# A change to a kernel

A Trainium2 kernel in raw Bass. Each change is traced through the code before it is run; then its result is given, and at the end why.

## The inputs

From the reference program:

~~~python
D_MODEL = 1024
BATCH = 1
SEQ = 256
DEPTH = 2
CHUNK = 64
EPS = 1e-6
GMLP_BLOCK = 128
A_HEADS = 4
A_WIDTH = D_MODEL // 2
A_HEAD_DIM = A_WIDTH // A_HEADS
POOL_WINDOWS = (2, 4, 8, 16)
B_GROUPS = len(POOL_WINDOWS)
B_WIDTH = D_MODEL // 2
B_GROUP_DIM = B_WIDTH // B_GROUPS
AB_IN_WIDTH = 2 * A_WIDTH + B_WIDTH
AB_OUT_WIDTH = A_WIDTH + B_WIDTH
RWKV_HEAD_DIM = 64
RWKV_HEADS = D_MODEL // RWKV_HEAD_DIM
DECAY_RANK = max(32, round(1.8 * D_MODEL ** 0.5 / 32) * 32)
AAA_RANK = max(32, round(1.8 * D_MODEL ** 0.5 / 32) * 32)
MV_RANK = max(32, round(1.3 * D_MODEL ** 0.5 / 32) * 32)
GATE_RANK = max(32, round(0.6 * D_MODEL ** 0.8 / 32) * 32)
GN_EPS = 64e-5
FFN_HIDDEN = ((8 * D_MODEL // 3 + 255) // 256) * 256
N_EVEN = (DEPTH + 1) // 2
N_ODD = DEPTH // 2
DEPTH_2 = 1
CONV_DIM = 1024
CONV_KERNEL = 31
N_HEADS = 8
QK_NOPE_DIM = 128
QK_ROPE_DIM = 64
V_HEAD_DIM = 128
Q_LORA_RANK = 384
KV_LORA_RANK = 256
ROPE_THETA = 10000.0
Q_BLOCK = 128
N_BRANCHES = 2
def setup_inputs(seed=0):
    out = dict(first_inputs(seed))
    for name, value in second_inputs(seed + 1).items():
        if name != "x":
            out[name + "_2"] = value
    return out
def setup_inputs(seed=0):
    import zlib
    import numpy as np
    out = dict(_drawn_inputs(seed))
    spreads = {}
    factors = {'ffn_norm': 2.889,
     'final_norm': 2.98,
     'sgu_gain': 6.13,
     'rwkv_w1': 8.0,
     'rwkv_w2': 8.0,
     'rwkv_a0': 3.2,
     'rwkv_a1': 3.386,
     'rwkv_a2': 3.439,
     'rwkv_k_k': 3.658,
     'rwkv_ln_w': 3.125,
     'rwkv_ln_b': 6.662,
     'b_ada_2': 3.875,
     'g_pre_mix_2': 7.677,
     'g_post_mix_2': 28.172,
     'g_pre_mlp_2': 24.687,
     'g_post_mlp_2': 30.048,
     'conv_b_2': 64.0,
     'conv_norm_g_2': 44.976,
     'conv_norm_b_2': 200.0,
     'q_norm_g_2': 8.0,
     'kv_norm_g_2': 8.0}
    for name, (base, spread) in spreads.items():
        noise = np.random.default_rng([zlib.crc32(name.encode()), seed]).standard_normal(out[name].shape)
        drawn = base * np.exp(spread * noise) if base else spread * noise
        out[name] = __import__('jax').numpy.asarray(drawn.astype(out[name].dtype))
    for name, factor in factors.items():
        out[name] = (out[name] * factor).astype(out[name].dtype)
    return out
~~~

## The kernel

This version passes the check below. Parts that the changes do not touch are left out, as marked.

~~~python
from contextlib import ExitStack
import numpy as np
import concourse.bass as bass
from concourse import mybir
F32 = mybir.dt.float32
F32R = mybir.dt.float32r
I32 = mybir.dt.int32
ACT = mybir.ActivationFunctionType
ALU = mybir.AluOpType
AX_X = mybir.AxisListType.X
P = 128
D = 1024
SEQ = 256
NT = SEQ // P
KT = D // P
EPS = 1e-6
GN_EPS = 64e-5
FFN = 2816
FC = 256
NFFN = FFN // FC
# ... lines 21 to 25 left out
HD = 64
CH = 64
# ... lines 28 to 30 left out
NOPE, ROPE, VD = 128, 64, 128
QL, KL = 384, 256
CK = 31
SLOT = 2048
# ... lines 35 to 87 left out
SHARED = {
    "ff_act": (("ffn0.act", 22), ("ffn1.act", 22), ("mlp.act", 16)),
    "ff_mT": (("ffn0.mT", 11), ("ffn1.mT", 11), ("mlp.mT", 16)),
    "ff_h": (("ffn0.h", 11), ("ffn1.h", 11), ("mlp.h", 16)),
    "ff_gh": (("ffn0.gh", 11), ("ffn1.gh", 11), ("mlp.gh", 16)),
    "ff_gl": (("ffn0.gl", 11), ("ffn1.gl", 11), ("mlp.gl", 16)),
    "dma_1": (("conv_rows", 16), ("wkv.a0", 128), ("fin_vec", 16)),
    "dma_2": (("more_masks", 16), ("wkv.a1", 128), ("post_vec", 32)),
# ... lines 96 to 109 stand in the diff
    "pe_10": (("rank_T", 4), ("at.s", 8)),
    "pe_11": (("logit", 8), ("at.T", 8)),
    "pe_12": (("cum", 1), ("conv_mm", 8)),
    "pe_18": (("ffn0.out", 3), ("ffn1.out", 3), ("ukv.k", 1), ("out.t", 4), ("mlp.out", 3)),
# ... lines 114 to 201 left out
def B(name):
    return BASE.get(name, 0)
IN_ORDER = (1, 2, 0)
OUT_ORDER = ((1, 1), (0, 1), (0, 0), (1, 0))
O_ORDER = ((0, 0), (1, 0), (0, 1), (1, 1))
class Plan:
    def __init__(self):
        self.uses, self.loads, self.next = [0, 0, 0], [0, 0, 0], 2
        self.order, self.at = [], {}
        self.spared = [0, 0, 0]
    def block(self, name, width=SLOT, dmas=1, slot=None, spare=False):
# ... lines 213 to 215 left out
        self.at[name] = (s, self.uses[s], self.loads[s], width)
# ... lines 217 to 220 left out
        self.at[name] = (list(self.uses), list(self.loads))
# ... lines 222 to 265 left out
def build(nc, A, masks_d, pool_d, out):
    plan = make_plan()
    ctx = ExitStack()
    with ctx:
        def sb(name, shape, dt=F32):
            return ctx.enter_context(nc.sbuf_tensor(name, shape, dt))
        sems = {}
        def S(name):
            name = HOME.get(name, name)
            if name not in sems:
                sems[name] = ctx.enter_context(nc.semaphore(name.replace(".", "_")))
            return sems[name]
# ... lines 278 to 285 left out
        xl, xl_plain = rounded("xl", [P, KT, SEQ])
        gh, gh_plain = rounded("gh", [P, 2, SEQ])
        gl, gl_plain = rounded("gl", [P, 2, SEQ])
        wide = sb("wide", [P, 11 * 2048])
# ... lines 290 to 296 left out
        side = sb("side", [P, D])
# ... lines 298 to 300 left out
        ones = sb("ones", [P, P])
# ... lines 302 to 307 left out
        ps = ctx.enter_context(nc.psum_tensor("ps", [P, 8, 512], F32))
        def W(i, off=0, n=2048):
            return wide[:, i * 2048 + off:i * 2048 + off + n]
        def W3(i, a, off=0, n=2048):
            return W(i, off, n).rearrange("p (a b) -> p a b", a=a)
        ident = masks[:, 0:P]
# ... lines 314 to 337 left out
        ccol, unused, first = sm(8), sm(1), sm(1)
        modc = sm(48)
        left, left_eps = sm(4), sm(4)
        sc1, sc2 = sm(8), sm(8)
# ... lines 342 to 400 left out
        block = ctx.enter_context(nc.Block())
        @block.sync
        def _(sp):
# ... lines 404 to 489 left out
            def load_ffn(l):
                uses, _ = plan.at[f"ffn{l}"]
                gate, up, down = A["ffn_w_gate"][l], A["ffn_w_up"][l], A["ffn_w_down"][l]
                def load_gu(c):
                    n0 = c * FC if isinstance(c, int) else sp.snap(c * FC)
# ... lines 495 to 519 left out
            def load_mlp():
                uses, _ = plan.at["mlp"]
                up, down = A["w_mlp_in_2"][0], A["w_mlp_out_2"][0]
                def load_up(s, c, use):
                    n0 = c * FC if isinstance(c, int) else sp.snap(c * FC)
# ... lines 525 to 551 left out
            sp.dma_start(W(6, 256, D)[0:CK, :], A["conv_w_2"][0]).then_inc(S("conv_rows"), 16)
            sp.dma_start(W3(4, 4, 0, 512), A["sgu_w_s"][0].rearrange("h i j -> i h j")).then_inc(S("sgu_w"), 16)
            sp.dma_start(W(4, 1536, 512), A["sgu_gain"][0].partition_broadcast(P)).then_inc(S("sgu_gain"), 16)
            load_block(plan.order[4])
            sp.dma_start(W3(4, 4, 1024, 512), A["pool_w"][0].rearrange("g c d -> c g d")).then_inc(S("mixw"), 16)
# ... lines 557 to 559 left out
            sp.dma_start(ccol, A["c_2"][0].rearrange("(p k) -> p k", k=KT)).then_inc(S("c_loaded"), 16)
            sp.dma_start(posi[:, :], A["positions_2"][0].rearrange("(t p) -> p t", p=P), allow_slow_non_contiguous=True).then_inc(S("pos"), 16)
            for name in plan.order[6:]:
                if name in ("ffn0", "ffn1"):
                    load_ffn(int(name[3]))
                elif name == "mlp":
# ... lines 566 to 568 left out
            for t in range(NT):
                for c in range(2):
                    sp.wait_ge(S("post2.add"), B("post2.add") + 2 * t + c + 1)
# ... lines 572 to 580 stand in the diff
            pool.wait_ge(S("ones"), B("ones") + 1)
            nc.gpsimd.memset(lowr[64:65, 0:2 * SEQ], 1.0).then_inc(S("lowr_one"), 1)
# ... lines 583 to 586 left out
            pool.wait_ge(S("near_unit"), B("near_unit") + 1)
            pool.wait_ge(S("wst"), B("wst") + 1)
# ... lines 589 to 600 stand in the diff
                return ap.rearrange("p (h c) -> p h c", c=HD)
            tmps = WKV_TMP(W, raw, xh_plain)
            def near_rows(g):
                blocks = tmps[g]["xt"].rearrange("p (y u b c) -> p y u b c", y=2, u=4, b=4)
                pairs = tmps[g]["xt"].rearrange("p (u n) -> p u n", u=8)
                rows = NEAR_ROWS(W, g // 2).rearrange("p (y g u c) -> p y g u c", y=2, g=2, u=4)[:, :, g % 2]
# ... lines 607 to 609 left out
                nc.gpsimd.tensor_tensor(rows, blocks[:, :, :, 0, :], blocks[:, :, :, 1, :], ALU.add).then_inc(S("near_rows"), 1)
            for hh in range(2):
                o, n0 = slice(512 * hh, 512 * hh + 512), B("fold") + 4 * hh
                for t in range(NT):
                    b0 = t * RH + 8 * hh
                    nc.gpsimd.tensor_tensor(by_head(BTERM(W, side, gh_plain, gl_plain, hh, t)), by_head(vv[:, t, o]),
                                            bon[:, b0:b0 + 8].unsqueeze(2).to_broadcast([P, 8, HD]), ALU.mult).then_inc(S("fold"), 1)
                pool.wait_ge(S("ln_vec"), B("ln_vec") + 32)
                for t in range(NT):
                    bt = BTERM(W, side, gh_plain, gl_plain, hh, t)
                    pool.wait_ge(S("fold"), n0 + 1 + t)
# ... lines 621 to 626 left out
            for hh in range(2):
                o, n0 = slice(512 * hh, 512 * hh + 512), B("fold") + 8 + 4 * hh
# ... lines 629 to 631 left out
                for t in range(NT):
                    bt = BTERM(W, side, gh_plain, gl_plain, hh, t)
                    pool.wait_ge(S("fold"), n0)
                    nc.gpsimd.tensor_tensor(bt, bt, GATE(xl_plain, hh, t), ALU.mult).then_inc(S("fold"), 1)
                for t in range(NT):
                    gate = GATE(xl_plain, hh, t)
                    pool.wait_ge(S("fold"), n0 + 1 + t)
                    nc.gpsimd.tensor_tensor(gate, gate, LN(wh_plain)[:, o], ALU.mult).then_inc(S("fold"), 1)
# ... lines 640 to 652 stand in the diff
                pe.matmul(o, lh, rh, start=start, stop=False)
# ... lines 654 to 657 left out
            def spin(bank, n):
                for _ in range(n):
                    pe.matmul(ps[:, bank, 0:P], ident, ident, start=True, stop=True)
            def arrive(name):
                s, use, _, _ = plan.at[name]
# ... lines 663 to 676 left out
            def linear(what, xname, n_chunks, xcount=0, n=512, free=None, after=None, by_tile=False, c0=0):
                for c in range(c0, n_chunks):
                    if free:
                        free(c)
                    o = [ps[:, 2 * t + c if by_tile else 2 * (c % 2) + t, 0:n] for t in range(NT)]
                    for k in range(2):
                        s = arrive((what, c, k))
                        if c == 0:
                            pe.wait_ge(S(xname), B(xname) + xcount + 4 * (k + 1))
                        half(s, range(4 * k, 4 * k + 4), o, n, k == 0, k == 1).then_inc(w_used[s], 1)
                        if after and (c, k) in after:
                            after[c, k]()
# ... lines 689 to 730 left out
            def ffn_loop(l, added):
                f = f"ffn{l}"
                uses, _ = plan.at[f]
                def gu_half(k, c, b):
                    pe.wait_ge(lo_ready[k], uses[k] + c + 1)
                    pe.wait_ge(lo_ready[k], uses[k] + 1)
                    m = half(k, range(4 * k, 4 * k + 4), [ps[:, b, :], ps[:, b + 1, :]], 512, k == 0, k == 1)
                    m.then_inc(w_used[k], 1)
                def body(i, first, before_last=False):
                    if not first:
                        pe.wait_ge(S(f + ".h"), B(f + ".h") + i + 1)
                    gu_half(0, i + 1, 4)
                    pe.wait_ge(S(f + ".h"), B(f + ".h") + i + 1)
                    pe.wait_ge(S(f + ".h"), B(f + ".h") + 1)
                    hidden_transposes(f)
                    gu_half(1, i + 1, 4)
                    pe.wait_ge(S(f + ".gl"), B(f + ".gl") + i + 1)
                    pe.wait_ge(lo_ready[2], uses[2] + i + 1)
                    pe.wait_ge(lo_ready[2], uses[2] + 1)
                    down_part(2, 0, first)
                    if before_last:
                        pe.wait_ge(S(f + ".h"), B(f + ".h") + i + 2)
                        hidden_transposes(f)
                    down_part(2, 1, first).then_inc(w_used[2], 1)
                pe.wait_ge(S(f + ".xl"), B(f + ".xl") + 4)
                pe.wait_ge(lo_ready[0], uses[0] + 1)
                m = half(0, range(0, 2), [ps[:, 0, :], ps[:, 1, :]], 512, True, False)
                pe.wait_ge(S(added), B(added) + 4)
                raw_transposes(f, (2, 3))
                m = half(0, range(2, 4), [ps[:, 0, :], ps[:, 1, :]], 512, False, False, 2)
                m.then_inc(w_used[0], 1)
                pe.wait_ge(S(f + ".xl"), B(f + ".xl") + 8)
                gu_half(1, 0, 0)
                body(0, True)
                with pe.Fori(1, NFFN - 2) as i:
                    body(i, False)
                body(NFFN - 2, False, True)
                pe.wait_ge(S(f + ".gl"), B(f + ".gl") + NFFN)
                pe.wait_ge(lo_ready[0], uses[0] + NFFN + 1)
                last_down(f)
# ... lines 771 to 806 left out
                def body(c, s_next, use_next):
                    pe.wait_ge(S("mlp.act"), B("mlp.act") + c)
                    pe.wait_ge(S("mlp.act"), B("mlp.act") + 1)
                    up_turned(s_next, use_next)
                    down(c)
# ... lines 812 to 1179 left out
            def next_state(hh, c):
# ... lines 1181 to 1184 left out
                for j in range(4):
                    for e in range(2):
                        rows, o = slice(64 * e, 64 * e + 64), slice(256 * hh + j * HD, 256 * hh + (j + 1) * HD)
                        m = pe.matmul(ps[rows, b, j * HD:(j + 1) * HD], f[rows, o], src[rows, o], start=True, stop=True)
                m.then_inc(S("state_F"), 1)
            def from_states(hh, t):
                pe.wait_ge(S("wkv.done"), B("wkv.done") + 2 * hh + t + 1)
                pe.wait_ge(S("state"), B("state") + 2 * hh + t + 1)
                for j in range(4):
                    for p in range(1 - t, 2):
                        src = WKV_S(W, side, 2 * t + p)
                        for e in range(2):
                            rows, o = slice(64 * e, 64 * e + 64), slice(256 * hh + j * HD, 256 * hh + (j + 1) * HD)
# ... lines 1198 to 1268 left out
            pe.wait_ge(S("mix1.add"), B("mix1.add") + 2)
# ... lines 1270 to 1296 stand in the diff
                arrive(("glu", 0, 1))
# ... lines 1298 to 1304 left out
            def glu_free(c):
                if c >= 2:
# ... lines 1307 to 1314 stand in the diff
                            m = turn(ps[:, 4 + c, j * SEQ + t * P:j * SEQ + (t + 1) * P],
# ... lines 1316 to 1322 stand in the diff
                for k in range(2):
                    s = arrive(("lat", n, k))
                    half(s, range(4 * k, 4 * k + 4), o, nw, k == 0, k == 1).then_inc(w_used[s], 1)
                    if (n, k) == (0, 0):
                        turn_u(3)()
            lat = W(3, 0, 2 * 704).rearrange("p (t n) -> p t n", t=NT)
            def turn_latents():
                pe.wait_ge(S("lat_n"), B("lat_n") + 4)
                pe.wait_ge(S("u_put"), B("u_put") + 4)
# ... lines 1332 to 1403 left out
            def scores(j):
                if j:
                    pe.wait_ge(S("at.sc"), B("at.sc") + 4 * j)
                for t in range(NT):
# ... lines 1408 to 1411 left out
                    for e in range(2):
                        rows = slice(64 * e, 64 * e + 64)
# ... lines 1414 to 1520 left out
        def _(act):
            n_chain = [0]
            def link(ins):
                ins.then_inc(S("act_chain"), 1)
                n_chain[0] += 1
                act.wait_ge(S("act_chain"), B("act_chain") + n_chain[0])
# ... lines 1527 to 1533 left out
            def split(*names):
                for name in names:
                    s, use, loaded, width = plan.at[name]
                    split_hi(s, use, loaded, width)
# ... lines 1538 to 1589 left out
            def ffn_loop(f, uses, loads, per, fn, before_gh=None, after_gh=None, after_first=None):
                def gu(k, c):
                    split_hi(k, uses[k] + c, loads[k] + per[k] * c + per[k])
                def body(i, last):
                    if last:
                        split_hi(0, uses[0] + NFFN, loads[0] + per[0] * NFFN + per[2])
                    else:
                        gu(0, i + 1)
                    act.wait_ge(w_used[1], uses[1] + i + 1)
                    if not isinstance(i, int):
                        act.wait_ge(S(f + ".h"), B(f + ".h") + i)
                        act.wait_ge(S(f + ".h"), B(f + ".h") + 1)
                    elif i > 0:
                        act.wait_ge(S(f + ".h"), B(f + ".h") + i)
                    for t in range(NT):
                        act.activation(silu[:, t, :], ps[:, FFN_BANK(i) + t, 0:FC], fn, scale=nrs[f][:, t:t + 1]).then_inc(S(f + ".act"), 1)
                    if not last:
                        gu(1, i + 1)
                    elif before_gh:
                        before_gh()
                    act.wait_ge(S(f + ".mT"), B(f + ".mT") + i + 1)
                    if not last:
                        act.wait_ge(w_used[2], uses[2] + i)
                    act.wait_ge(S(f + ".mT"), B(f + ".mT") + 1)
                    act.activation((xh if last else gh)[:, 0:2, :], ps[:, 6, :].rearrange("p (a n) -> p a n", a=2), ACT.Copy).then_inc(S(f + ".gh"), 1)
                    if not last:
                        split_hi(2, uses[2] + i, loads[2] + per[2] * i + per[2])
                    elif after_gh:
                        after_gh()
                for n in range(3):
                    body(n, False)
                    if after_first:
                        after_first(n)
                with act.Fori(3, NFFN - 1) as i:
                    body(i, False)
                body(NFFN - 1, True)
            def mlp_loop():
                uses, loads = plan.at["mlp"]
                free = [n - m for n, m in zip(uses, plan.spared)]
# ... lines 1629 to 1646 left out
                def body(c, s, use):
                    last = isinstance(c, int) and c == NMLP - 1
                    act.wait_ge(w_used[s], free[s] + use + 1)
                    act.wait_ge(w_used[s], free[s] + 1)
                    act.wait_ge(S("mlp.h"), B("mlp.h") + c)
                    act.wait_ge(S("mlp.h"), B("mlp.h") + 1)
                    act.activation(silu[:, :, :], ps[:, 4 + s, :].rearrange("p (a n) -> p a n", a=2), ACT.Relu).then_inc(S("mlp.act"), 1)
                    if last:
                        split_hi(0, uses[0] + NMLP // 2, loads[0] + 16 * (NMLP // 2) + 16)
                    elif not isinstance(c, int):
                        up(s, use + 1)
                    act.wait_ge(S("mlp.h"), B("mlp.h") + c + 1)
                    act.wait_ge(S("mlp.h"), B("mlp.h") + 1)
                    if not last:
                        act.wait_ge(w_used[2], free[2] + c)
                    act.activation((xh if last else gh)[:, 0:2, :], hmid[:, :, :], ACT.Copy).then_inc(S("mlp.gh"), 1)
                    if not last:
                        split_hi(2, uses[2] + c, loads[2] + 16 * c + 16, spared=plan.spared[2])
# ... lines 1665 to 1677 left out
            s0, _, loaded, _ = plan.at["ab_in", 1, 0]
# ... lines 1679 to 1687 left out
            s1, _, loaded, _ = plan.at["ab_in", 1, 1]
# ... lines 1689 to 1699 left out
            for t in range(NT):
                act.activation(za[:, t, AW:D], ps[:, t, :], ACT.Gelu, scale=nrs["mix0"][:, t:t + 1]).then_inc(S("v_ready"), 1)
# ... lines 1702 to 1706 left out
            for t in range(NT):
                act.activation(zb[:, t, :], ps[:, 2 + t, :], ACT.Copy, scale=nrs["mix0"][:, t:t + 1]).then_inc(S("zb_ready"), 1)
            split(("ab_in", 0, 1), ("ab_out", 1, 1), ("ab_out", 0, 1))
            used(act, ("ab_in", 0, 0))
            for b in range(2):
                act.wait_ge(S("yb_T"), B("yb_T") + b + 1)
                for j in range(2):
                    kt = 2 * b + j
                    act.activation(xh[:, kt, :], ps[:, 6 + b, j * SEQ:(j + 1) * SEQ], ACT.Identity,
                                   scale=col("pool_scale", kt)).then_inc(S("ab.yh"), 1)
            used(act, ("ab_in", 0, 1))
            for t in range(NT):
                act.activation(za[:, t, 0:AW], ps[:, t, :], ACT.Gelu, scale=nrs["mix0"][:, t:t + 1]).then_inc(S("u_ready"), 1)
            split(("ab_out", 0, 0))
            for b in range(2):
                act.wait_ge(S("ya_T"), B("ya_T") + b + 1)
# ... lines 1723 to 1725 left out
            u_, l_ = plan.at["ffn0"]
            split_hi(0, u_[0], l_[0] + 32)
            split_hi(1, u_[1], l_[1] + 32)
            norm_hi("ffn0", "ffn_norm", 0, kps=(0, 1))
# ... lines 1730 to 1737 stand in the diff
                if n == 2:
                    return
                w, i, a, b = ((rank_wa, 1, 0, RANK), (rank_wa, 4, RANK, 2 * RANK))[n]
                for kt in range(KT):
                    m = act.activation(w[1][:, kt, a:b], w[0][:, kt, a:b], ACT.Copy, scale=col("rwkv_mu", i * KT + kt))
# ... lines 1743 to 1747 left out
            ffn_loop("ffn0", u_, l_, (32, 32, 16), ACT.Silu, lambda: split(("k", 0, 0)), first_k_block, ranks_by_mix)
            for t in range(NT):
                act.wait_ge(S("ffn0.add"), B("ffn0.add") + 2 * (t + 1))
# ... lines 1751 to 1756 stand in the diff
                    kt = 4 * k + j
                    act.activation(hT_of["mix1"][:, kt, t * P:(t + 1) * P], turned("mix1", t, k)[:, j, :], ACT.Identity,
                                   scale=col("mix_norm", KT + kt)).then_inc(S("mix1.hA"), 1)
# ... lines 1760 to 1818 left out
            def decay_exps(n):
                buf = DECAY_BUF[n % 2]
# ... lines 1821 to 1828 left out
            for n in range(2 * NT):
                buf = DECAY_BUF[n % 2]
# ... lines 1831 to 1841 left out
            def bank(g, i):
# ... lines 1843 to 1940 left out
            for t in range(NT):
# ... lines 1942 to 1954 stand in the diff
            norm_std("ffn1", "mix1.add", 4)
            act.wait_ge(S("ffn1.rs"), B("ffn1.rs") + 1)
            def late_vectors(n):
                if n == 0:
                    act.dma_start(W(8, 0, D), A["final_norm"].partition_broadcast(P)).then_inc(S("fin_vec"), 16)
                    act.dma_start(W(6, 0, D), A["g_post_mix_2"][0].partition_broadcast(P)).then_inc(S("post_vec"), 16)
                    act.dma_start(W(6, D, D), A["g_post_mlp_2"][0].partition_broadcast(P)).then_inc(S("post_vec"), 16)
            def second_glu_block():
                sqrt_table()
                s, use, loaded, _ = plan.at["glu", 0, 1]
                act.wait_ge(raw_loaded[s], loaded)
                act.wait_ge(w_used[s], use)
                act.activation(wh[:, s, 0:1024], raw[:, s, 0:1024], ACT.Copy).then_inc(S("glu.half"), 1)
                act.activation(wh[:, s, 1024:SLOT], raw[:, s, 1024:SLOT], ACT.Copy).then_inc(hi_ready[s], 1)
            ffn_loop("ffn1", u_, l_, (32, 32, 16), ACT.Silu, lambda: split(("glu", 0, 0)), second_glu_block, late_vectors)
            for t in range(NT):
                act.wait_ge(S("ffn1.add"), B("ffn1.add") + 2 * (t + 1))
# ... lines 1972 to 1980 left out
            act.wait_ge(S("modc"), B("modc") + 1)
# ... lines 1982 to 1998 left out
            def u_put(c):
# ... lines 2000 to 2041 left out
            gates = wide[:, 6 * 2048:8 * 2048].rearrange("p (t n) -> p t n", t=NT)
# ... lines 2043 to 2163 left out
            u_, l_ = plan.at["mlp"]
# ... lines 2165 to 2210 left out
        def _(v):
            n_chain = [0]
            def link(ins):
                ins.then_inc(S("dve_chain"), 1)
                n_chain[0] += 1
                v.wait_ge(S("dve_chain"), B("dve_chain") + n_chain[0])
# ... lines 2217 to 2221 left out
            def split(*names):
                for name in names:
                    s, use, _, width = plan.at[name]
                    split_lo(s, use, width)
            def spare_lo(n):
                s, use, _, _ = plan.at["out", n, 1]
# ... lines 2228 to 2259 left out
            def modulated(name, t, k, scale, shift):
                v.wait_ge(S(name + ".T"), B(name + ".T") + 2 * t + k + 1)
                for j in range(4):
                    kt = 4 * k + j
# ... lines 2264 to 2274 stand in the diff
            def copy_lo(name, banks, kps=range(4)):
                for kp, b in enumerate(banks):
# ... lines 2277 to 2282 left out
            def down_done(f, uses, t, c):
                if (t, c) == (NT - 1, 1):
                    v.wait_ge(w_used[0], uses[0] + NFFN + 1)
# ... lines 2286 to 2291 left out
            def add_linear(lin, name, c, k=1):
                used(v, (lin, c, k))
# ... lines 2294 to 2320 stand in the diff
                    if not last:
                        ada(ride[0])
                        split_lo(1, uses[1] + i + 1)
                        ada(ride[1])
# ... lines 2325 to 2332 stand in the diff
                    if not last:
# ... lines 2334 to 2347 stand in the diff
                def rows_body(c):
# ... lines 2349 to 2357 left out
                    v.wait_ge(S("mlp.gh"), B("mlp.gh") + c + 1)
# ... lines 2359 to 2362 left out
                def body(c, s, use):
                    last = isinstance(c, int) and c == NMLP - 1
                    v.wait_ge(S("mlp.act"), B("mlp.act") + c + 1)
                    v.wait_ge(S("mlp.act"), B("mlp.act") + 1)
                    v.wait_ge(S("mlp.gl"), B("mlp.gl") + c)
                    v.wait_ge(S("mlp.gl"), B("mlp.gl") + 1)
                    v.tensor_tensor(hmid[:, :, :], silu[:, :, :], silu[:, :, :], ALU.mult).then_inc(S("mlp.h"), 1)
                    if last:
                        split_lo(0, uses[0] + NMLP // 2)
                    elif not isinstance(c, int):
                        split_lo(s, uses[s] + use + 1)
                    v.wait_ge(S("mlp.gh"), B("mlp.gh") + c + 1)
                    v.wait_ge(S("mlp.gh"), B("mlp.gh") + 1)
                    hi, lo = (xh, xl) if last else (gh, gl)
                    v.tensor_tensor(lo[:, 0:2, :], hmid[:, :, :], f32(hi[:, 0:2, :]), ALU.subtract).then_inc(S("mlp.gl"), 1)
                    if not last:
                        split_lo(2, uses[2] + c)
# ... lines 2380 to 2399 left out
            s1, use1, _, _ = plan.at["ab_in", 1, 1]
# ... lines 2401 to 2435 left out
            for t in range(NT):
                v.wait_ge(S("u_ready"), B("u_ready") + t + 1)
                v.wait_ge(S("spatial"), B("spatial") + t + 1)
# ... lines 2439 to 2449 left out
            split_lo(0, plan.at["ffn0"][0][0])
            add_linear("ab_out", "mix0.add", 0, 0)
            split_lo(1, plan.at["ffn0"][0][1])
            norm_lo("ffn0", "ffn_norm", 0, kps=(0, 1))
            add_linear("ab_out", "mix0.add", 1, 0)
            norm_lo("ffn0", "ffn_norm", 0, kps=(2, 3))
# ... lines 2456 to 2462 stand in the diff
                v.wait_ge(S("mix1.T"), B("mix1.T") + 2 * t + k + 1)
# ... lines 2464 to 2474 left out
            for t, c in ((0, 0), (0, 1), (1, 0)):
                add_down("ffn0", u_, t, c)
# ... lines 2477 to 2482 stand in the diff
            gained_turn(1, 1)
# ... lines 2484 to 2510 left out
            def key_half(c):
                o = slice(c * 512, (c + 1) * 512)
                v.tensor_tensor(kk[:, :, o], k[:, :, o], W(9, c * 512, 512).unsqueeze(1).to_broadcast([P, NT, 512]), ALU.mult).then_inc(S("kk"), 1)
# ... lines 2514 to 2561 left out
            for t in range(NT):
                for c in range(2):
                    n = 2 * t + c
                    o = slice(c * 512, (c + 1) * 512)
                    buf = DECAY_BUF[n % 2]
# ... lines 2567 to 2582 left out
            def bank(g, i):
# ... lines 2584 to 2832 left out
            split_lo(0, plan.at["ffn1"][0][0])
            norm_lo("ffn1", "ffn_norm", KT, kps=(0, 1))
            add_linear("o", "mix1.add", 1)
            split_lo(1, plan.at["ffn1"][0][1])
            norm_lo("ffn1", "ffn_norm", KT, kps=(2, 3))
            v.wait_ge(S("mix1.add"), B("mix1.add") + 4)
            row_scales("ffn1")
# ... lines 2840 to 2848 stand in the diff
            v.wait_ge(S("fin_vec"), B("fin_vec") + 16)
            for t in range(NT):
                for c in range(2):
                    add_down("ffn1", u_, t, c)
                    o = slice(c * 512, (c + 1) * 512)
                    v.wait_ge(S("ffn1.add"), B("ffn1.add") + 2 * t + c + 1)
# ... lines 2855 to 2861 stand in the diff
            v.wait_ge(S("pre.xD"), B("pre.xD") + 1)
# ... lines 2863 to 2865 left out
            modulated_lo("pre", 0, 1)
# ... lines 2867 to 2878 stand in the diff
            ub = lowr[:, 512:1024].rearrange("p (t n) -> p t n", t=NT)
            gb1, gb2 = GB1(W), side
            cv = W3(2, KT)
            taps = [(kt, k) for tiles in CONV_DVE for k in range(CK) for kt in tiles]
            step_of = {tap: n + 1 for n, tap in enumerate(taps)}
            def conv(n):
                for _ in range(min(n, len(taps))):
# ... lines 2886 to 2888 left out
                    if k == 0:
                        v.wait_ge(S("u_put"), B("u_put") + kt // 2 + 1)
                        m = v.tensor_scalar(cv[:, kt, :], src, w, col("conv_b_2", kt), ALU.mult, ALU.add)
                    else:
                        v.wait_ge(S("conv_step"), B("conv_step") + step_of[kt, k - 1])
# ... lines 2894 to 2905 stand in the diff
                link(v.tensor_copy(posf, posi[:, :]))
# ... lines 2907 to 2920 left out
            for c in range(4):
                for t in range(NT):
                    v.wait_ge(S("glu_s"), B("glu_s") + 2 * c + t + 1)
                    v.tensor_tensor(W(U_AT[c][0], U_AT[c][1] + t * 256, 256), ps[:, 2 * (c % 2) + t, 0:256], ub[:, t, :], ALU.mult)\
                     .then_inc(S("glu"), 1)
# ... lines 2926 to 3109 left out
            u_ = plan.at["mlp"][0]
# ... lines 3111 to 3150 left out
def GB1(W):
    return W(10, 1024, D)
# ... lines 3153 to 3165 left out
DECAY_BUF = (3, 9)
# ... lines 3167 to 3169 left out
def U_PAD(wide):
    n = SEQ + CK - 1
    return wide[:, 0:KT * n].rearrange("p (a n) -> p a n", a=KT)
CONV_PE = 2
# ... lines 3174 to 3177 left out
def DIAGS(W):
# ... lines 3179 to 3187 stand in the diff
def HALF(g):
# ... lines 3189 to 3192 left out
def BK(wide, g, h, x, n):
    c = 2048 + (((g % 2) * (RH // 2) + h // 2) * 2 + x) * P + (h % 2) * HD
    return wide[:, c:c + n]
def E2(wide, t, i, n=1):
# ... lines 3197 to 3202 left out
    half = p ^ (crossed & (q // 2))
# ... lines 3204 to 3250 left out
        consts.append(nc.dram_tensor(name, a.shape, F32, kind="ExternalInput").ap())
# ... lines 3252 to 3255 left out
~~~

## The check

Each version is built for the chip and then run in the instruction-level simulator with its race detector on. The run must end, and the outputs must be finite and agree with the reference within bounds. A version can fail by a data race, a semaphore race, a deadlock, NaN or inf, wrong values, a read of memory that it has not written, or a refusal by the build. The simulator fills memory that was never written with NaN and refuses most reads of bytes that still belong to an earlier tile.

## Change 1, to the kernel above

~~~diff
--- before.py
+++ after.py
@@ -96,14 +96,19 @@
     "dma_3": (("x_loaded", 16), ("near_stored", 32)),
     "dma_4": (("sgu_w", 16), ("near_loaded", 32)),
     "dma_5": (("x_first", 16), ("sgu_gain", 16), ("inverse_stored", 32)),
+    "dma_6": (("c_loaded", 16), ("gada3", 32)),
+    "dma_7": (("ada_stored", 16), ("ada_tree", 112), ("mod_in", 32), ("gate_stored", 16), ("gate_tree", 112), ("gate_in", 32)),
+    "dma_8": (("ada0", 96), ("gada0", 32)),
+    "dma_9": (("ada1", 80), ("gada1", 32)),
+    "dma_10": (("ada2", 80), ("gada2", 32)),
     "pool_1": (("ones", 1), ("fold", 16)),
     "pool_2": (("lowr_one", 1), ("near_zero", 1), ("near_unit", 1), ("near_rows", 8)),
     "pe_1": (("cols_T", 1), ("y_T", 4)),
     "pe_2": (("conv_T", 1), ("wst_T", 1), ("rw.T", 4)),
     "pe_3": (("mix0.T", 4), ("ffn1.T", 4)),
-    "pe_4": (("spatial", 2), ("mod_T", 2)),
+    "pe_4": (("spatial", 2),),
     "pe_5": (("pooled_T", 2), ("pre.T", 4)),
-    "pe_6": (("yb_T", 2), ("gates_T", 1)),
+    "pe_6": (("yb_T", 2),),
     "pe_7": (("ya_T", 2), ("u_T", 4)),
     "pe_8": (("ffn0.T", 4), ("lq.T", 3)),
     "pe_9": (("mix1.T", 4), ("ro_T", 3)),
@@ -572,9 +577,10 @@
                     sp.dma_start(out[0, t * P:(t + 1) * P, c * 512:(c + 1) * 512], h[:, t, c * 512:(c + 1) * 512]).then_inc(S("stored"), 16)
             sp.wait_ge(S("stored"), B("stored") + 64)
         ada_src = A["w_ada_2"][0].rearrange("(p k) n -> p k n", k=KT)
-        NADA = 6 * D // 256
-        ada_raw = [W3(w, KT) for w in (7, 9, 3, 4)]
-        ada_acc = wide[:, 0:6 * D]
+        ada_raw = {"ada" + str(i): W3(w, 4) for i, w in enumerate((7, 2, 3))}
+        ada_raw.update({"gada" + str(i): W3(w, 4) for i, w in enumerate((7, 9, 3, 4))})
+        ada_md = nc.dram_tensor("ada_sums", (P, 4 * D), F32).ap()
+        gate_md = nc.dram_tensor("gate_sums", (P, 2 * D), F32).ap()
         @block.gpsimd
         def _(pool):
             nc.gpsimd.memset(ones[:, :], 1.0).then_inc(S("ones"), 1)
@@ -589,12 +595,36 @@
             pool.wait_ge(S("lowr_one"), B("lowr_one") + 1)
             nc.gpsimd.memset(W3(4, 4, 512, 512)[64:128, :, 0:64], 0.0).then_inc(S("wst_masked"), 1)
             def load_ada(j):
-                for b in range(2):
-                    n0 = ADA_AT(2 * j + b)
-                    pool.dma_start(ada_raw[2 * (j % 2) + b], ada_src[:, :, n0:n0 + 256])\
-                        .then_inc(S(f"ada{2 * (j % 2) + b}"), 16)
+                block, k = ADA_PLACE(j)
+                n0 = ADA_COLS[block]
+                pool.dma_start(ada_raw[ADA_BUF(j)[0]], ada_src[:, 4 * k:4 * k + 4, n0:n0 + 512]).then_inc(S(ADA_BUF(j)[0]), 16)
+            def load_next_ada(j, before):
+                pool.wait_ge(S("ada_step"), 8 * ((j - before) // 2) + 7 + (j - before) % 2)
+                load_ada(j)
+            def partition_sums(md, acc, name):
+                n = acc.shape[1]
+                pool.dma_start(md, acc).then_inc(S(name + "_stored"), 16)
+                pool.wait_ge(S(name + "_stored"), B(name + "_stored") + 16)
+                rows = md.rearrange("p (a n) -> p a n", n=D)
+                for i in range(7):
+                    m = P >> (i + 1)
+                    pool.dma_start(rows[0:m], rows[m:2 * m], accum_op=ALU.add, max_dma_last_dim=4 * D).then_inc(S(name + "_tree"), 16)
+                    pool.wait_ge(S(name + "_tree"), B(name + "_tree") + 16 * (i + 1))
+            pool.wait_ge(S("wst_masked"), B("wst_masked") + 1)
+            pool.wait_ge(S("ya_T"), B("ya_T") + 2)
+            for j in range(3):
+                load_ada(j)
+            pool.wait_ge(S("acc_zero"), B("acc_zero") + 2)
+            for n in range(2):
+                pool.dma_start(wide[0:1, n * 2 * D:(n + 1) * 2 * D], A["b_ada_2"][:, n * 3 * D:(n * 3 + 2) * D]).then_inc(S("acc_bias"), 16)
+            for j in range(3, NADA_EARLY):
+                load_next_ada(j, 3)
+            pool.wait_ge(S("ada_step"), 4 * NADA_EARLY)
+            partition_sums(ada_md, wide[:, 0:4 * D], "ada")
+            for n in range(2):
+                pool.dma_start(modc[:, 3 * n * KT:(3 * n + 2) * KT], ada_md[0, n * 2 * D:(n + 1) * 2 * D].rearrange("(k p) -> p k", p=P),
+                               allow_slow_non_contiguous=True).then_inc(S("mod_in"), 16)
             vv = W3(6, NT)
-            pool.wait_ge(S("wst_masked"), B("wst_masked") + 1)
             pool.wait_ge(S("scaled"), B("scaled") + 16)
             pool.wait_ge(S("rkv"), B("rkv") + 12)
             def by_head(ap):
@@ -640,13 +670,17 @@
             pool.wait_ge(S("wkv.done"), B("wkv.done") + NG)
             pool.wait_ge(S("wkv.st"), B("wkv.st") + NG)
             pool.wait_ge(S("y_gated"), B("y_gated") + 2)
-            load_ada(0)
-            load_ada(1)
+            for j in range(NADA_EARLY, NADA_EARLY + 4):
+                load_ada(j)
             pool.wait_ge(S("acc_zero"), B("acc_zero") + 3)
-            pool.dma_start(ada_acc[0:1, :], A["b_ada_2"]).then_inc(S("acc_bias"), 16)
-            for j in range(2, NADA // 2):
-                pool.wait_ge(S("ada_step"), B("ada_step") + 16 * (j - 1))
-                load_ada(j)
+            for n, m_ in enumerate((2, 5)):
+                pool.dma_start(wide[0:1, n * D:(n + 1) * D], A["b_ada_2"][:, m_ * D:(m_ + 1) * D]).then_inc(S("acc_bias"), 16)
+            for j in range(NADA_EARLY + 4, NADA):
+                load_next_ada(j, 4)
+            pool.wait_ge(S("ada_step"), 4 * NADA)
+            partition_sums(gate_md, wide[:, 0:2 * D], "gate")
+            for n, dst in enumerate((GB1(W), side[:, :])):
+                pool.dma_start(dst, gate_md[0, n * D:(n + 1) * D].partition_broadcast(P)).then_inc(S("gate_in"), 16)
         @block.tensor
         def _(pe):
             def mm3(o, lh, ll, rh, rl, start, stop):
@@ -1270,27 +1304,12 @@
             raw_transposes("ffn1", (0, 1))
             o_part(1, 1, 1)
             ffn_loop(1, "mix1.add")
-            def modulation_columns(parts, bank):
-                for m_ in parts:
-                    for kt in range(KT):
-                        m = pe.matmul(ps[:, bank, m_ * KT + kt:m_ * KT + kt + P], ada_acc[:, m_ * D + kt * P:m_ * D + (kt + 1) * P],
-                                      ones[:, :], start=True, stop=True)
-                m.then_inc(S("mod_T"), 1)
-            def gate_rows():
-                pe.wait_ge(S("u_put"), B("u_put") + 1)
-                for n, m_ in enumerate((2, 5)):
-                    for c in range(2):
-                        m = pe.matmul(ps[:, 4 + 2 * n + c, :], ones[:, :], ada_acc[:, m_ * D + c * 512:m_ * D + (c + 1) * 512],
-                                      start=True, stop=True)
-                m.then_inc(S("gates_T"), 1)
             def first_glu():
                 o = [ps[:, t, :] for t in range(NT)]
-                pe.wait_ge(S("ada_step"), B("ada_step") + 8 * NADA)
-                pe.wait_ge(S("ffn1.add"), B("ffn1.add") + 2)
-                modulation_columns((0, 1), 0)
+                spin(7, 12)
                 tile_transposes("pre", 0)
-                modulation_columns((3, 4), 1)
                 s0, s1 = arrive(("glu", 0, 0)), plan.at["glu", 0, 1][0]
+                spin(7, 8)
                 pe.wait_ge(S("pre.xl"), B("pre.xl") + 2)
                 quarter(s0, range(0, 4), 0, o[0], True, False)
                 tile_transposes("pre", 1)
@@ -1307,8 +1326,6 @@
                     pe.wait_ge(S("glu"), B("glu") + 2 * (c - 1))
             def turn_u(c):
                 def turns():
-                    if c:
-                        pe.wait_ge(S("gates"), B("gates") + 4)
                     pe.wait_ge(S("glu"), B("glu") + 2 * (c + 1))
                     for j in range(2):
                         for t in range(NT):
@@ -1316,7 +1333,7 @@
                                      W(U_AT[c][0], U_AT[c][1] + t * 256 + j * P, P))
                     m.then_inc(S("u_T"), 1)
                 return turns
-            linear("glu", "pre.xl", 4, c0=1, free=glu_free, after={(1, 0): turn_u(0), (1, 1): gate_rows, (2, 0): turn_u(1), (3, 0): turn_u(2)})
+            linear("glu", "pre.xl", 4, c0=1, free=glu_free, after={(1, 0): turn_u(0), (2, 0): turn_u(1), (3, 0): turn_u(2)})
             for n, nw in ((0, QL), (1, KL + ROPE)):
                 pe.wait_ge(S("glu"), B("glu") + 2 * (n + 3))
                 o = [ps[:, 2 * (n % 2) + t, 0:nw] for t in range(NT)]
@@ -1730,8 +1747,12 @@
             norm_hi("ffn0", "ffn_norm", 0, kps=(2, 3))
             norm_std("ffn0", "mix0.add", 4)
             act.wait_ge(S("ffn0.rs"), B("ffn0.rs") + 1)
+            def zeros(i):
+                act.activation(W3(i, 16), ident.unsqueeze(1).to_broadcast([P, 16, P]), ACT.Copy, scale=0.0).then_inc(S("acc_zero"), 1)
             def ranks_by_mix(n):
                 if n == 0:
+                    zeros(0)
+                    zeros(1)
                     act.wait_ge(S("c_loaded"), B("c_loaded") + 16)
                     act.activation(ccol, ccol, ACT.Silu).then_inc(S("c_act"), 1)
                     act.wait_ge(S("rw_w1"), B("rw_w1") + 48)
@@ -1751,6 +1772,7 @@
                 row_square("mix1", h[:, t, :], t, W3(2, NT)[:, t, :])
                 act.wait_ge(S("mix1.sq"), B("mix1.sq") + t + 1)
                 act.activation(nsd["mix1"][:, t:t + 1], nss["mix1"][:, t:t + 1], ACT.Sqrt, bias=eps).then_inc(S("mix1.std"), 1)
+            act.wait_ge(S("ada_stored"), B("ada_stored") + 16)
             for t, k in ((0, 1), (1, 0)):
                 act.wait_ge(S("mix1.T"), B("mix1.T") + 2 * t + k + 1)
                 for j in range(4):
@@ -1942,13 +1964,9 @@
                 group_std(1, t)
             copy_hi("rw", RW_BANKS, (2, 3))
             split(("o",) + O_ORDER[3])
-            def zeros(i):
-                act.activation(W3(i, 16), ident.unsqueeze(1).to_broadcast([P, 16, P]), ACT.Copy, scale=0.0).then_inc(S("acc_zero"), 1)
             u_, l_ = plan.at["ffn1"]
             zeros(0)
             split_hi(0, u_[0], l_[0] + 32)
-            zeros(1)
-            zeros(2)
             norm_hi("ffn1", "ffn_norm", KT, kps=(0, 1))
             split_hi(1, u_[1], l_[1] + 32)
             norm_hi("ffn1", "ffn_norm", KT, kps=(2, 3))
@@ -2264,11 +2282,9 @@
                     v.tensor_scalar(hT_of[name][:, kt, t * P:(t + 1) * P], turned(name, t, k)[:, j, :], scale[:, kt:kt + 1],
                                     shift[:, kt:kt + 1], ALU.mult, ALU.add).then_inc(S(name + ".hT"), 1)
             def modulation(n, m_, scale, gain):
-                v.wait_ge(S("mod_T"), B("mod_T") + n + 1)
-                link(v.tensor_copy(modc[:, m_ * KT:(m_ + 2) * KT], ps[:, n, m_ * KT:(m_ + 2) * KT]))
+                v.wait_ge(S("mod_in"), B("mod_in") + 32)
                 v.scalar_tensor_tensor(out=scale, in0=modc[:, (m_ + 1) * KT:(m_ + 2) * KT], scalar=1.0, in1=cols[:, ROWS[gain]:ROWS[gain] + KT],
                                        op0=ALU.add, op1=ALU.mult).then_inc(S("modc"), 1)
-                v.wait_ge(S("modc"), B("modc") + n + 1)
             def modulated_lo(name, t, k):
                 o, tk = slice(4 * k, 4 * k + 4), slice(t * P, (t + 1) * P)
                 v.tensor_tensor(xl[:, o, tk], hT_of[name][:, o, tk], f32(xh[:, o, tk]), ALU.subtract).then_inc(S(name + ".xl"), 2)
@@ -2294,27 +2310,27 @@
                 for t in range(NT):
                     o = slice(c * 512, (c + 1) * 512)
                     v.tensor_tensor(h[:, t, o], h[:, t, o], ps[:, 2 * c + t, :], ALU.add).then_inc(S(name), 1)
-            ada_left = [(j, k, b) for j in range(NADA // 2) for k in range(KT) for b in range(2)]
+            ada_left = [(q, k, b) for q in range(NADA // 2) for k in range(4) for b in range(2)]
             def ada(count):
-                for _ in range(min(count, len(ada_left))):
-                    j, k, b = ada_left.pop(0)
-                    buf, n = 2 * (j % 2) + b, 16 * j + 2 * k + b
+                for _ in range(count):
+                    q, k, b = ada_left.pop(0)
+                    j, n = 2 * q + b, 8 * q + 2 * k + b
+                    (block, half), (buf, use) = ADA_PLACE(j), ADA_BUF(j)
                     if k == 0:
-                        v.wait_ge(S(f"ada{buf}"), B(f"ada{buf}") + 16 * (j // 2 + 1))
-                    else:
-                        v.wait_ge(S("ada_step"), B("ada_step") + n - 1)
-                    o = ada_acc[:, ADA_AT(2 * j + b):ADA_AT(2 * j + b) + 256]
-                    v.scalar_tensor_tensor(out=o, in0=ada_raw[buf][:, k, :], scalar=ccol[:, k:k + 1], in1=o,
+                        v.wait_ge(S(buf), B(buf) + 16 * (use + 1))
+                    if n >= 2:
+                        v.wait_ge(S("ada_step"), n - 1)
+                    o = wide[:, (block % 8) * 512:(block % 8) * 512 + 512]
+                    v.scalar_tensor_tensor(out=o, in0=ada_raw[buf][:, k, :], scalar=ccol[:, 4 * half + k:4 * half + k + 1], in1=o,
                                            op0=ALU.mult, op1=ALU.add).then_inc(S("ada_step"), 1)
-            def ffn_loop(f, uses, ride=(0, 0, 0, 0), before_gl=None):
+            def ffn_loop(f, uses, rides, before_gl=None):
                 def body(i, last):
+                    ride = rides[i]
                     split_lo(0, uses[0] + i + 1)
-                    if not (isinstance(i, int) and i == 0):
+                    if i:
                         v.wait_ge(S(f + ".mT"), B(f + ".mT") + i)
                     for t in range(NT):
                         v.wait_ge(S(f + ".act"), B(f + ".act") + i * 2 + t + 1)
-                        if not isinstance(i, int):
-                            v.wait_ge(S(f + ".act"), B(f + ".act") + 1)
                         m = v.scalar_tensor_tensor(out=hmid[:, t, :], in0=ps[:, FFN_BANK(i) + t, FC:2 * FC], scalar=nrs[f][:, t:t + 1],
                                                    in1=silu[:, t, :], op0=ALU.mult, op1=ALU.mult)
                     m.then_inc(S(f + ".h"), 1)
@@ -2325,8 +2341,6 @@
                     elif before_gl:
                         before_gl()
                     v.wait_ge(S(f + ".gh"), B(f + ".gh") + i + 1)
-                    if not isinstance(i, int):
-                        v.wait_ge(S(f + ".gh"), B(f + ".gh") + 1)
                     hi, lo = (xh, xl) if last else (gh, gl)
                     v.tensor_tensor(lo[:, 0:2, :], ps[:, 6, :].rearrange("p (a n) -> p a n", a=2), f32(hi[:, 0:2, :]), ALU.subtract)\
                      .then_inc(S(f + ".gl"), 1)
@@ -2334,14 +2348,8 @@
                         ada(ride[2])
                         split_lo(2, uses[2] + i)
                         ada(ride[3])
-                body(0, False)
-                if any(ride):
-                    for i in range(1, NFFN - 1):
-                        body(i, False)
-                else:
-                    with v.Fori(1, NFFN - 1) as i:
-                        body(i, False)
-                body(NFFN - 1, True)
+                for i in range(NFFN):
+                    body(i, i == NFFN - 1)
             def mlp_loop():
                 uses, _ = plan.at["mlp"]
                 free = [n - m for n, m in zip(uses, plan.spared)]
@@ -2456,7 +2464,9 @@
             v.wait_ge(S("mix0.add"), B("mix0.add") + 4)
             row_scales("ffn0")
             v.wait_ge(S("ffn0.rs"), B("ffn0.rs") + 1)
-            ffn_loop("ffn0", plan.at["ffn0"][0], before_gl=lambda: split(("k", 0, 0)))
+            v.wait_ge(S("c_act"), B("c_act") + 1)
+            v.wait_ge(S("acc_bias"), B("acc_bias") + 32)
+            ffn_loop("ffn0", plan.at["ffn0"][0], RIDE0, before_gl=lambda: split(("k", 0, 0)))
             u_ = plan.at["ffn0"][0]
             hT, xx = W3(0, KT), W3(1, KT)
             def gained_turn(t, k):
@@ -2477,6 +2487,7 @@
             v.wait_ge(S("ffn0.add"), B("ffn0.add") + 2)
             normed("mix1", 0)
             add_down("ffn0", u_, 1, 1)
+            v.wait_ge(S("ada_stored"), B("ada_stored") + 16)
             gained_turn(0, 0)
             v.wait_ge(S("ffn0.add"), B("ffn0.add") + 4)
             normed("mix1", 1)
@@ -2840,9 +2851,10 @@
             v.wait_ge(S("ffn1.rs"), B("ffn1.rs") + 1)
             upad = U_PAD(wide)
             u_ = plan.at["ffn1"][0]
-            v.wait_ge(S("c_act"), B("c_act") + 1)
-            v.wait_ge(S("acc_bias"), B("acc_bias") + 16)
-            ffn_loop("ffn1", u_, (5, 7, 3, 5), before_gl=lambda: split(("glu", 0, 0)))
+            modulation(0, 0, sc1, "g_pre_mix_2")
+            modulation(1, 3, sc2, "g_pre_mlp_2")
+            v.wait_ge(S("acc_bias"), B("acc_bias") + 64)
+            ffn_loop("ffn1", u_, RIDE1, before_gl=lambda: split(("glu", 0, 0)))
             s_glu = plan.at["glu", 0, 1][0]
             v.wait_ge(S("glu.half"), B("glu.half") + 1)
             v.tensor_tensor(wl[:, s_glu, 0:1024], raw[:, s_glu, 0:1024], f32(wh[:, s_glu, 0:1024]), ALU.subtract)
@@ -2855,7 +2867,7 @@
                     v.tensor_tensor(u_fin[:, t, o], h[:, t, o], W(8, c * 512, 512), ALU.mult).then_inc(S("fin.u"), 1)
             v.wait_ge(S("fin.u"), B("fin.u") + 4)
             normed("pre", 0)
-            modulation(0, 0, sc1, "g_pre_mix_2")
+            v.wait_ge(S("modc"), B("modc") + 2)
             modulated("pre", 0, 0, sc1, modc)
             v.wait_ge(S("pre.hT"), B("pre.hT") + 4)
             v.tensor_copy(xh[:, 0:4, 0:P], hT_of["pre"][:, 0:4, 0:P]).then_inc(S("pre.xD"), 1)
@@ -2867,12 +2879,12 @@
             s_, use_, _, _ = plan.at["glu", 0, 1]
             v.wait_ge(hi_ready[s_], use_ + 1)
             v.tensor_tensor(wl[:, s_, 1024:SLOT], raw[:, s_, 1024:SLOT], f32(wh[:, s_, 1024:SLOT]), ALU.subtract).then_inc(lo_ready[s_], 1)
-            modulation(1, 3, sc2, "g_pre_mlp_2")
             modulated("pre", 1, 1, sc1, modc)
             for k in range(2):
                 v.wait_ge(S("pre.xh"), B("pre.xh") + 2 + k)
                 modulated_lo("pre", 1, k)
             split(("glu", 1, 0))
+            v.wait_ge(S("gate_stored"), B("gate_stored") + 16)
             v.memset(upad[:, :, 0:CK - 1], 0.0)
             v.wait_ge(S("fin.root"), B("fin.root") + 1)
             v.reciprocal(nrs["fin"], nss["fin"]).then_inc(S("fin.rs"), 1)
@@ -2894,12 +2906,12 @@
                         m = v.scalar_tensor_tensor(out=cv[:, kt, :], in0=src, scalar=w, in1=cv[:, kt, :], op0=ALU.mult, op1=ALU.add)
                     m.then_inc(S("conv_step"), 1)
             def gain_rows():
-                v.wait_ge(S("gates_T"), B("gates_T") + 1)
+                v.wait_ge(S("gate_in"), B("gate_in") + 32)
                 v.wait_ge(S("post_vec"), B("post_vec") + 32)
                 for n, dst in enumerate((gb1, gb2)):
                     for b in range(2):
                         o = slice(b * 512, (b + 1) * 512)
-                        v.tensor_tensor(dst[:, o], ps[:, 4 + 2 * n + b, :], W(6, n * D + b * 512, 512), ALU.mult).then_inc(S("gates"), 1)
+                        v.tensor_tensor(dst[:, o], dst[:, o], W(6, n * D + b * 512, 512), ALU.mult).then_inc(S("gates"), 1)
             split(("glu", 1, 1))
             def angles():
                 v.wait_ge(S("pos"), B("pos") + 16)
@@ -3179,9 +3191,18 @@
     return [W(8, o, P) for o in range(0, TAP_BATCH * P, P)], [W(3, o, P) for o in range(0, TAP_BATCH * P, P)]
 def DIAG_BATCH(W, i, n):
     return W((8, 3)[i % 2], 0, n * P).rearrange("p (k a c) -> p k a c", a=CONV_PE, c=CH)
-def ADA_AT(n):
-    return (n * 256 + 2 * D) % (6 * D)
+ADA_COLS = (0, 512, D, D + 512, 3 * D, 3 * D + 512, 4 * D, 4 * D + 512, 2 * D, 2 * D + 512, 5 * D, 5 * D + 512)
+NADA = 24
+NADA_EARLY = 16
+def ADA_PLACE(j):
+    q, b = j // 2, j % 2
+    block = 2 * (q // 2) + b
+    return block, q % 2
+def ADA_BUF(j):
+    return ("ada" + str(j % 3), j // 3) if j < NADA_EARLY else ("gada" + str((j - NADA_EARLY) % 4), (j - NADA_EARLY) // 4)
 T_BANK = {"mix1": (4, 6), "pre": (4, 6), "pre2": (6, 0)}
+RIDE0 = [(0, 0, 0, 0), (2, 2, 2, 2)] + [(2, 2, 1, 2)] * 8 + [(0, 0, 0, 0)]
+RIDE1 = [(1, 1, 1, 1)] * 8 + [(0, 0, 0, 0)] * 3
 NG = 4
 def HEADS(g, q, e=0):
     return 8 * (g // 2) + 2 * q + e
~~~

### Trace

1. The hunks, in diff order.
   - SHARED: adds dma_6 to dma_10 and drops mod_T and gates_T from pe_4 and pe_6.
   - Buffers: ada_raw becomes [P,4,512] views of wide slots 7, 2, 3 (early) and 7, 9, 3, 4 (late). DRAM tensors ada_sums and gate_sums are new.
   - Pool: load_next_ada and partition_sums are new, and load_ada has a new body. Early loads follow ya_T, with mod_in into modc. Late loads follow y_gated, with gate_in into GB1 and side.
   - PE: modulation_columns and gate_rows go, with their waits; spin(7, ...) comes in; turn_u loses its gates wait.
   - ACT: zeros(0) and zeros(1) move into ranks_by_mix(0). A wait on ada_stored is added before mix1.hA. zeros(0) stays before ffn1.
   - DVE: modulation reads modc by mod_in. ada and ffn_loop take rides, and both FFN loops unroll. Waits on c_act and acc_bias are added before the ffn0 loop, on ada_stored before gained_turn(0, 0), and on gate_stored before the upad memset. gain_rows works in place.
   - Helpers: ADA_COLS, ADA_PLACE, ADA_BUF, RIDE0, RIDE1.

2. Do the piece indices cover the matrix? ADA_PLACE(0..3) gives (0,0), (1,0), (0,1), (1,1), and j=4 gives (2,0). The middle piece j=13 has q=6 and gives (7,0). The last, j=23, has q=11, b=1 and gives (11,1). So 12 blocks of 512 columns appear twice each, for k rows 0:4 and 4:8. DVE uses `ccol[:, 4 * half + k:...]`, matching `ada_src[:, 4 * k:4 * k + 4, ...]`. Blocks 0..7 sit in columns 0:4096, which is slots 0 and 1. Blocks 8..11 fold to 0:2048, slot 0. The bias rows use the same layout: source 0:2D and 3D:5D early, 2D and 5D late. Indices close.

3. Do the rides add up? RIDE0 has 1+1+8+1 = 11 entries, with 8 + 8*7 = 64 steps. RIDE1 has 8+3 = 11 entries and 32 steps. The total is 96, equal to the length of ada_left (12*4*2). Pool waits for `4 * NADA_EARLY` = 64 and `4 * NADA` = 96. These agree.

4. Is buffer reuse guarded? Step n = 8q+2k+b. The final step of piece j=2q+b is number 8q+6+b, so the count is 8q+7+b. load_next_ada(3, 3) waits for 7, the end of piece 0 in ada0. load_next_ada(4, 3) waits for 8, the end of piece 1. j=15 concerns piece 12 and waits for 55. Late, j=20 concerns piece 16 and waits for 71. All match. Accumulator reuse is two steps apart: `v.wait_ge(S("ada_step"), n - 1)` holds exactly when step n-2 is done.

5. Do the shared counts match? ada0 takes j=0,3,6,9,12,15, so 96. ada1 and ada2 take five each, so 80. Each gada takes two, so 32. In dma_7 the tree has 7 DMAs, 112, each waited in full before the next. The Trainium skill (DMA: Bandwidth & Descriptors) says only the completion semaphore orders a DMA that reads what an earlier one wrote; each tree level has that wait. Two mod_in DMAs share 32, and the reader waits for all 32. gate_stored starts after ada_step reaches 96, after DVE has passed its mod_in wait. The counts close.

6. Are the tree's bytes disjoint? At i=0, m=64: rows 64:128 are added into rows 0:64. At i=6, m=1: row 1 is added into row 0. Source and destination never overlap. Accumulation is issued from the gpsimd queue, as that page requires.

7. The new DVE waits before the first FFN are
   `v.wait_ge(S("c_act"), B("c_act") + 1)` and
   `v.wait_ge(S("acc_bias"), B("acc_bias") + 32)`, both ahead of `ffn_loop("ffn0", ..., RIDE0, ...)`.
   Who satisfies them? c_act comes from ACT: `act.activation(ccol, ccol, ACT.Silu).then_inc(S("c_act"), 1)`, inside ranks_by_mix under `if n == 0`. acc_bias comes from pool after `pool.wait_ge(S("acc_zero"), B("acc_zero") + 2)`, and those two increments are zeros(0) and zeros(1) in the same branch.

8. When does ACT run ranks_by_mix(0)? The call is `ffn_loop("ffn0", u_, l_, (32, 32, 16), ACT.Silu, lambda: ..., first_k_block, ranks_by_mix)`. By position the lambda is before_gh, first_k_block is after_gh and ranks_by_mix is after_first. The loop is `for n in range(3): body(n, False)` followed by `after_first(n)`. So ACT must leave body(0) before either the zeros or the Silu of ccol.

9. What does ACT's body(0) need? It writes silu twice, splits block (1, 1), then meets `act.wait_ge(S(f + ".mT"), B(f + ".mT") + i + 1)`, that is ffn0.mT at 1. Its copy `ps[:, 6, :]` to gh needs the transposed hidden tile.

10. Who raises ffn0.mT? The body of hidden_transposes is left out, but its place is printed. PE's body(0, True) runs gu_half(0, 1, 4), then `pe.wait_ge(S(f + ".h"), B(f + ".h") + i + 1)`, then `hidden_transposes(f)`. The calls number one for i=0, eight for i=1..8 and two for i=9, so 11, which equals the declared ("ffn0.mT", 11). Every such call follows an h wait, and the first needs ffn0.h at 1.

11. Who raises ffn0.h? DVE's body(0): the scalar_tensor_tensor into hmid, then `m.then_inc(S(f + ".h"), 1)`. That is inside DVE's ffn_loop, after the waits of step 7.

12. Could something break the ring? The chain is: DVE waits for c_act; c_act needs ACT past body(0); ACT waits for mT 1; PE waits for h 1; h needs DVE past c_act. Neither ACT nor PE can skip ahead, since each runs its own instruction stream in order. In the kernel before the change DVE waited on c_act only before the ffn1 loop, so the first h was free of it. The zero first entry of RIDE0 removes accumulation work from trip 0 but does not move the waits behind that trip. The acc_bias wait forms the same ring through pool, and would hold even without the c_act wait. The ring is real and independent of timing.

13. Remaining places. Early buffers in slots 2 and 3 overlap row_square's W3(2) and later users. Their last reads come by step 64 within ffn0, ahead of those users on DVE; what else used slots 2, 3 and 7 before is partly left out. hT and xx reuse slots 0 and 1 after waits on ada_stored in ACT and DVE, which closes reading by the store. gain_rows reads GB1 and side after `gate_in` + 32, in place and elementwise. upad overlaps the late accumulator and waits for gate_stored. No further fault is shown there.

14. Ranking: the ring of steps 7 to 12 is met at the first FFN, before any partition sum or gate row is used, and on every schedule. The forecast is that DVE, ACT, PE and pool stop at the start of ffn0 and the run cannot end.

Verdict before the run: it deadlocks (chance of passing: 2 in 100).

### Result

The version deadlocked.

~~~text
DeadlockException: Deadlock detected!
simulate(): machine quiescent with 5 timeline(s) still parked — deadlock:
  Core 0: ACT waits for PE, PE waits for DVE, DVE waits for ACT.
  The program has branches, so an instruction said to be still to come may never run.
  Core 0: ACT is stuck at I-5563 (EventSemaphore, just before kernel.py:1631): ff_mT (Sem177) is 0 and must be >= 1. PE I-1072 (Matmult, kernel.py:747) would add 1, but comes 29 instructions after I-1042, where PE is stuck; 9 more instructions would add to it.
  Core 0: PE is stuck at I-1042 (EventSemaphore, just before kernel.py:687): lo_ready0 (Sem106) is 4 and must be >= 5. DVE I-6744 (TensorTensor, kernel.py:2239) would add 1, but comes 1 instruction after I-6743, where DVE is stuck; 43 more instructions would add to it.
  Core 0: DVE is stuck at I-6743 (EventSemaphore, just before kernel.py:2239): act_13 (Sem184) is 0 and must be >= 1. ACT I-5571 (Activation, kernel.py:1757) would add 1, but comes 6 instructions after I-5563, where ACT is stuck; 10 more instructions would add to it.
  Core 0: SP is stuck at I-8663 (FusedRegOps, just before kernel.py:504): lo_ready0 (Sem106) is 4 and must be >= 5. DVE I-6744 (TensorTensor, kernel.py:2239) would add 1, but comes 1 instruction after I-6743, where DVE is stuck; 43 more instructions would add to it.
  Core 0: PL is stuck at I-473 (DMACopy, kernel.py:619): act_35 (Sem148) is 0 and must be >= 2. ACT I-5568 (Activation, kernel.py:1751) would add 1, but comes 4 instructions after I-5563, where ACT is stuck; 4 more instructions would add to it.
~~~

## Trying a fix

Steps 7 to 12 found it. `act_13` (c_act) holds DVE, `ff_mT` at 0 holds ACT, and `act_35` (acc_zero) holds PL. PE stops one wait before step 10's h wait, at `lo_ready0` 4 of 5, DVE's first split. The waits must follow DVE's trip 0 but precede ride step 0.

~~~diff
--- before.py
+++ after.py
@@ -2316,4 +2316,7 @@
                     q, k, b = ada_left.pop(0)
                     j, n = 2 * q + b, 8 * q + 2 * k + b
+                    if n == 0:
+                        v.wait_ge(S("c_act"), B("c_act") + 1)
+                        v.wait_ge(S("acc_bias"), B("acc_bias") + 32)
                     (block, half), (buf, use) = ADA_PLACE(j), ADA_BUF(j)
                     if k == 0:
@@ -2465,6 +2468,4 @@
             row_scales("ffn0")
             v.wait_ge(S("ffn0.rs"), B("ffn0.rs") + 1)
-            v.wait_ge(S("c_act"), B("c_act") + 1)
-            v.wait_ge(S("acc_bias"), B("acc_bias") + 32)
             ffn_loop("ffn0", plan.at["ffn0"][0], RIDE0, before_gl=lambda: split(("k", 0, 0)))
             u_ = plan.at["ffn0"][0]
~~~

DVE now finishes trip 0 and raises the second ffn0.h before either wait. ACT can then leave body(0), run both zeros and the Silu, and pool can load the bias. All 96 ride steps still follow both waits, and no count changes. The remaining risk lies in left-out users of wide slots 0 to 3, 7 and 10 and of side, which the early stop may have hidden. Chance of passing: 77 in 100.

The patched version stopped with an error in the simulator.

~~~text
RuntimeError: Attempt to update semaphore #119 dma_6 in software dma but it must start at 0 and instead its value is 16
~~~

### A second try, on top of the first

The first fault is gone: `dma_6` is reached only by pool's late load into gada3, well past ffn0, so another fault that the deadlock hid now shows. The change's line `"dma_6": (("c_loaded", 16), ("gada3", 32))` joins an SP DMA to a pool DMA. SP's load of ccol leaves 16, and pool's first software DMA on that semaphore must find 0. Step 5 checked only counts. The pairing must go. c_loaded can stand alone, as before the change. To keep the semaphore total, gada3 can follow mod_in in `dma_7`, where all DMAs are pool's. Its increment must then come after all 32 of mod_in, so pool waits for them first. gate_stored already follows ada_step 96, hence both gada3 reads. Groups `dma_8` to `dma_10` hold only pool loads.

~~~diff
--- before.py
+++ after.py
@@ -97,6 +97,5 @@
     "dma_4": (("sgu_w", 16), ("near_loaded", 32)),
     "dma_5": (("x_first", 16), ("sgu_gain", 16), ("inverse_stored", 32)),
-    "dma_6": (("c_loaded", 16), ("gada3", 32)),
-    "dma_7": (("ada_stored", 16), ("ada_tree", 112), ("mod_in", 32), ("gate_stored", 16), ("gate_tree", 112), ("gate_in", 32)),
+    "dma_7": (("ada_stored", 16), ("ada_tree", 112), ("mod_in", 32), ("gada3", 32), ("gate_stored", 16), ("gate_tree", 112), ("gate_in", 32)),
     "dma_8": (("ada0", 96), ("gada0", 32)),
     "dma_9": (("ada1", 80), ("gada1", 32)),
@@ -625,4 +624,5 @@
                 pool.dma_start(modc[:, 3 * n * KT:(3 * n + 2) * KT], ada_md[0, n * 2 * D:(n + 1) * 2 * D].rearrange("(k p) -> p k", p=P),
                                allow_slow_non_contiguous=True).then_inc(S("mod_in"), 16)
+            pool.wait_ge(S("mod_in"), B("mod_in") + 32)
             vv = W3(6, NT)
             pool.wait_ge(S("scaled"), B("scaled") + 16)
~~~

Pool now starts gada3 on a semaphore that only its own DMAs raised, with 160 already counted. DVE's mod_in wait stays sound, since later increments follow the counted ones. gada3 waits become 176 and 192, and gate_stored starts from 192. The semaphore total is unchanged. The new pool wait needs only its own DMAs, so it closes no ring. Remaining risk is the late part that has not run: gate sums, GB1 and side, whose left-out users may still overlap. Chance of passing: 76 in 100.

The patched version passed the check.

The pass confirms the moved waits and the split semaphore together; no chip ran the patched version, and neither the `mod_in` wait nor the `dma_7` move was tested alone. Both faults are cured. By the code, giving gada3 its own semaphore would also serve, without that wait, if one more semaphore is free; that was not run. As patched, pool holds its later work until modc is loaded, although only the gada3 load needs that order.

Some remarks need correcting. In try 1, PE is not one wait before the h wait: `gu_half` also has `pe.wait_ge(lo_ready[k], uses[k] + 1)` in between. That the waits must follow DVE's trip 0 is stricter than the printed ring asks, which opens once they come after trip 0's `ffn0.h` increment. ACT leaves body(0) on the first `ffn0.h`, not after the second, which itself waits for what ACT writes in body(1). In try 2, that `dma_6` is reached only by gada3 holds among pool's DMAs alone, since SP raises it through c_loaded. Step 5 did not check only counts: it also argued the order of the tree and of gate_stored.

## Why change 1 failed

The first fault is decided by the code: streams that run in order, with their waits in a cycle. A chip would hang too, since the Trainium skill gives each engine its own instruction stream and names unsatisfiable waits as a cause of hangs. Before the change DVE took the c_act wait ahead of the ffn1 loop, when ACT had long left its first ffn0 trip.

The second rule is the Trainium skill's for a DMA semaphore (DMA: Bandwidth & Descriptors): dedicate one, and have it at 0 at its first DMA use. The simulator enforces it for pool's software DMAs. Earlier, c_loaded and pool's ada loads had no shared entry among the printed ones. Who issues several members of the groups `dma_1` to `dma_5` is left out.

The trace in hindsight. The forecast of a deadlock at ffn0 was right, and steps 7 to 12 found its cause. Step 12's "PE waits for h 1" is a true dependency, for PE must pass that wait before the transposes, but it is not where PE stops: PE stops earlier, for the half that DVE's first `split_lo` of the loop supplies, and h 1 would be the next obstacle on DVE. Step 14 names four stopped engines; the message has five, with SP.

The recounts hold: 64 + 32 = 96 steps, waits 7, 8, 55 and 71, and 11 transposes. Step 5 leaves out dma_6, though "The counts close" is said of the whole: the count of 16 + 32 is right, but SP and pool both raise it, so step 13's "No further fault is shown there" missed a fault that the first hunk and the printed lines that issue the two loads show.

Step 13 also leaned on left-out lines for slots 2, 3 and 7. It orders the W3(2) use by DVE's own order, but `row_square` there runs on ACT; ACT's wait on `ffn0.add` is what puts it after DVE's loop. The pass of the patched version settles in the simulator that the tree, the accumulators, the four gada buffers and the in-place gates are sound as used.

To carry over. When a wait is hoisted before a loop shared by several engines, check what its producer's stream must pass first, such as a trip of its own loop, and whether any of that needs something the waiting engine does only after the wait. When DMAs are put on one semaphore, check who issues each, not only the counts: a software DMA must find it at 0 at its first use.
